# A change to a kernel

A Trainium2 kernel in raw Bass for eight cores. Each change is traced through the code before it is run; then its result is given, and at the end why.

## The inputs

From the reference program:

~~~python
D_MODEL = 1024
BATCH = 8
SEQ = 4096
DEPTH = 1
HEAD_DIM = 64
DIL_GROUPS = ((128, 1), (512, 4), (2048, 16))
DIL_HEADS = 4
DIL_WIDTH = len(DIL_GROUPS) * DIL_HEADS * HEAD_DIM
DIL_OUT = DIL_HEADS * HEAD_DIM
SWA_Q_HEADS = 16
SWA_KV_HEADS = 2
SWA_REP = SWA_Q_HEADS // SWA_KV_HEADS
SWA_WINDOW = 128
SWA_Q_WIDTH = SWA_Q_HEADS * HEAD_DIM
SWA_KV_WIDTH = SWA_KV_HEADS * HEAD_DIM
N_ALIBI_HEADS = SWA_Q_HEADS + len(DIL_GROUPS) * DIL_HEADS
ATTN_BLOCK = 128
SPLIT_SIZES = (DIL_WIDTH, DIL_WIDTH, DIL_WIDTH, SWA_Q_WIDTH, SWA_KV_WIDTH, SWA_KV_WIDTH, D_MODEL, D_MODEL)
SPLIT_POINTS = tuple(sum(SPLIT_SIZES[:i + 1]) for i in range(len(SPLIT_SIZES) - 1))
IN_COLS = sum(SPLIT_SIZES)
N_EXPERTS = 32
TOP_K = 4
D_FF = 1024
SWIGLU_LIMIT = 7.0
SWIGLU_ALPHA = 1.702
MOE_BLOCK = 128
LN_EPS = 1e-5
DEEPNORM_ALPHA = (2 * DEPTH) ** 0.25
DEEPNORM_BETA = (8 * DEPTH) ** -0.25
NEG_INF = -1e30
def setup_inputs(seed: int = 0) -> dict:
    key = jax.random.key(seed)
    ks = jax.random.split(key, 20)
    f32 = jnp.float32
    beta = DEEPNORM_BETA
    col_scale = jnp.concatenate([
        jnp.ones((2 * DIL_WIDTH,), f32), jnp.full((DIL_WIDTH,), beta, f32),
        jnp.ones((SWA_Q_WIDTH + SWA_KV_WIDTH,), f32), jnp.full((SWA_KV_WIDTH,), beta, f32),
        jnp.ones((2 * D_MODEL,), f32)])
    nrm = lambda k, shape: jax.random.normal(k, shape, f32)
    return {
        "x": nrm(ks[0], (BATCH, SEQ, D_MODEL)),
        "w_in": nrm(ks[1], (DEPTH, D_MODEL, IN_COLS)) * (D_MODEL ** -0.5) * col_scale,
        "sinks": 0.5 * nrm(ks[2], (DEPTH, SWA_Q_HEADS)),
        "w_proj_a": nrm(ks[3], (DEPTH, DIL_OUT, D_MODEL)) * (DIL_OUT ** -0.5),
        "w_proj_b": nrm(ks[4], (DEPTH, SWA_Q_WIDTH, D_MODEL)) * (SWA_Q_WIDTH ** -0.5),
        "w_out": nrm(ks[5], (DEPTH, D_MODEL, D_MODEL)) * (D_MODEL ** -0.5) * beta,
        "ln1_g": 1.0 + 0.05 * nrm(ks[6], (DEPTH, D_MODEL)),
        "ln1_b": 0.02 * nrm(ks[7], (DEPTH, D_MODEL)),
        "router_w": nrm(ks[8], (DEPTH, D_MODEL, N_EXPERTS)) * (D_MODEL ** -0.5),
        "router_b": 0.01 * nrm(ks[9], (DEPTH, N_EXPERTS)),
        "w_gate": nrm(ks[10], (DEPTH, N_EXPERTS, D_MODEL, D_FF)) * (D_MODEL ** -0.5),
        "b_gate": 0.02 * nrm(ks[11], (DEPTH, N_EXPERTS, D_FF)),
        "w_up": nrm(ks[12], (DEPTH, N_EXPERTS, D_MODEL, D_FF)) * (D_MODEL ** -0.5),
        "b_up": 0.02 * nrm(ks[13], (DEPTH, N_EXPERTS, D_FF)),
        "w_down": nrm(ks[14], (DEPTH, N_EXPERTS, D_FF, D_MODEL)) * (D_FF ** -0.5) * beta,
        "b_down": 0.02 * nrm(ks[15], (DEPTH, N_EXPERTS, D_MODEL)),
        "ln2_g": 1.0 + 0.05 * nrm(ks[16], (DEPTH, D_MODEL)),
        "ln2_b": 0.02 * nrm(ks[17], (DEPTH, D_MODEL)),
    }
~~~

## The kernel

This version passes the check below. Parts that the changes do not touch are left out, as marked.

~~~python
import numpy as np
from contextlib import ExitStack
import concourse.bass as bass
import concourse.mybir as mybir
from concourse.bass_utils import run_bass_kernel_spmd
F32 = mybir.dt.float32
BF16 = mybir.dt.bfloat16
I32 = mybir.dt.int32
U32 = mybir.dt.uint32
AF = mybir.ActivationFunctionType
ALU = mybir.AluOpType
AX = mybir.AxisListType
S = 4096
D = 1024
NT = S // 128
NCORES = 8
ALPHA = 2.0 ** 0.25
LN_EPS = 1e-5
NEG = -1.0e30
NE = 32
CAP = 640
NB = CAP // 128
SG = CAP // 2
NSLOT = NE * CAP
# ... lines 25 to 29 left out
def host_consts():
# ... lines 31 to 34 left out
    for m, (maxd, scale) in enumerate(MASKS):
# ... lines 36 to 70 left out
class Own:
    def __init__(self, sem):
        self.sem, self.n = sem, 0
    def mark(self, inst):
        inst.then_inc(self.sem, 1)
        self.n += 1
def build():
    nc = bass.Bass("TRN2", target_bir_lowering=False)
    x = nc.dram_tensor("x", [S, D], F32, kind="ExternalInput").ap()
    w_in = nc.dram_tensor("w_in", [D, IN_COLS], F32, kind="ExternalInput").ap()
# ... lines 81 to 83 left out
    out = nc.dram_tensor("out", [S, D], F32, kind="ExternalOutput").ap()
# ... lines 85 to 87 left out
    wpa_d = nc.dram_tensor("w_proj_a", [256, D], F32, kind="ExternalInput").ap()
    wpb_d = nc.dram_tensor("w_proj_b", [D, D], F32, kind="ExternalInput").ap()
    wo_d = nc.dram_tensor("w_out", [D, D], F32, kind="ExternalInput").ap()
    lnp_d = nc.dram_tensor("lnp", [128, 4 * D], F32, kind="ExternalInput").ap()
    rw_d = nc.dram_tensor("router_w", [D, 32], F32, kind="ExternalInput").ap()
    rb_d = nc.dram_tensor("rb", [128, 32], F32, kind="ExternalInput").ap()
    cst_d = nc.dram_tensor("cst", [128, 320], F32, kind="ExternalInput").ap()
    wgate_d = nc.dram_tensor("w_gate", [32, D, D], F32, kind="ExternalInput").ap()
    wup_d = nc.dram_tensor("w_up", [32, D, D], F32, kind="ExternalInput").ap()
    wdown_d = nc.dram_tensor("w_down", [32, D, D], F32, kind="ExternalInput").ap()
    bgu_d = nc.dram_tensor("bgu", [128, 512], F32, kind="ExternalInput").ap()
    bdn_d = nc.dram_tensor("b_down", [32, D], F32, kind="ExternalInput").ap()
    y32_d = nc.dram_tensor("y32_scratch", [S, D], F32, kind="ExternalOutput").ap()
    xs_d = nc.dram_tensor("xs_scratch", [NSLOT, D], BF16, kind="ExternalOutput").ap()
    ys_d = nc.dram_tensor("ys_scratch", [NSLOT + 128, D], BF16, kind="ExternalOutput").ap()
    gs_d = nc.dram_tensor("gs_scratch", [NSLOT, 1], F32, kind="ExternalOutput").ap()
    gT_d = nc.dram_tensor("gT_scratch", [32, S], F32, kind="ExternalOutput").ap()
    es = ExitStack()
    with es:
        def sb(name, shape, dt, st=es):
            return st.enter_context(nc.sbuf_tensor("sb_" + name, shape, dt))
        def ps(name, shape, dt, st=es):
            return st.enter_context(nc.psum_tensor("ps_" + name, shape, dt))
        def sem(name):
            return es.enter_context(nc.semaphore(name))
# ... lines 113 to 119 left out
        idx_all = sb("idx_all", [128, NT * 4], I32)
        gate_all = sb("gate_all", [128, NT * 4], F32)
        cst = sb("cst", [128, 320], F32)
        utri, ones_f, iota_e, ebase = cst[:, 0:128], cst[:, 128:256], cst[:, 256:288], cst[:, 288:320]
        W0 = sb("W0", [128, 8192], BF16)
        OT0 = sb("OT0", [128, 5120], BF16)
        XM = sb("XM", [128, 36864], BF16)
        xm = XM[:].rearrange("p (c t) -> p c t", c=8)
        xT, mT = xm[:, :, 512:S + 512], xm[:, :, 0:S]
        v_own = Own(sem("v_own"))
# ... lines 130 to 132 left out
        with ExitStack() as p1:
            negd = sb("negd", [128, 4, 256], F32, p1)
            QT = [sb("QT%d" % i, [128, S + 128], BF16, p1) for i in range(2)]
            KT = [sb("KT0", [128, S], BF16, p1), OT0]
            V = [sb("V%d" % i, [128, NT, 2, 65], BF16, p1) for i in range(2)]
            wq = [sb("wq%d" % i, [128, 8, 128], BF16, p1) for i in range(2)]
            wk = [sb("wk%d" % i, [128, 8, 128], BF16, p1) for i in range(2)]
            wv = [sb("wv%d" % i, [128, 8, 128], BF16, p1) for i in range(2)]
            bias = [sb("bias%d" % i, [128, 2, 512], F32, p1) for i in range(2)]
            tmp = [sb("tmp%d" % i, [128, 2, 512], F32, p1) for i in range(2)]
            PT = [sb("PT%d" % i, [128, 2, 512], BF16, p1) for i in range(4)]
            ob = [sb("ob%d" % i, [128, 4, 2, 64], BF16, p1) for i in range(2)]
            raw = [sb("raw%d" % i, [128, 2, 2, 65], F32, p1) for i in range(3)]
            den = [sb("den%d" % i, [128, 2, 2], F32, p1) for i in range(2)]
            minus = sb("minus", [128, 4, 2], F32, p1)
            with ExitStack() as p0:
                xb = [sb("xb%d" % i, [128, 4, D], BF16, p0) for i in range(2)]
                pst = [ps("pst%d" % i, [128, 1024], BF16, p0) for i in range(4)]
            nd = [sb("nd%d" % i, [128, 4, 3, 2, 65], F32, p1) for i in range(2)]
            oc = [sb("oc%d" % i, [128, 4, 2, 64], BF16, p1) for i in range(2)]
            pS = [ps("pS%d" % i, [128, 2, 512], F32, p1) for i in range(2)]
            pj = [ps("pj%d" % i, [128, 512], F32, p1) for i in range(2)]
            pO = [ps("pO%d" % i, [128, 2, 2, 65], F32, p1) for i in range(2)]
# ... lines 156 to 171 left out
        def sp_1(e):
# ... lines 173 to 175 left out
            for u in range(NU):
# ... lines 177 to 189 left out
                elif g > 0:
                    i = nd - 1
                    r = DIL[g]
                    nbs = NT // r
# ... lines 194 to 202 left out
        def pool_1(e):
# ... lines 204 to 224 left out
            def bias_of(j):
# ... lines 226 to 228 left out
                for h in range(2):
                    for kb in range(2):
                        m = e.tensor_scalar(out=bias[j % 2][:, h, kb * 256:(kb + 1) * 256], in0=negd[:, g, :],
                                            scalar1=float(slopes_of(g, p)[h]), scalar2=None, op0=ALU.mult)
                m.then_inc(s1_bias, 1)
            def sums_in(i):
                pp, t = i // 8, i % 8
                if i == 0:
                    e.wait_ge(s0_tr, NT)
# ... lines 238 to 244 left out
            def combine(i):
# ... lines 246 to 248 left out
                p_own.mark(e.tensor_tensor(out=b[:, :, 0, :, :], in0=b[:, :, 0, :, :], in1=b[:, :, 1, :, :], op=ALU.add))
                e.wait_ge(p_own.sem, p_own.n)
                p_own.mark(e.tensor_tensor(out=b[:, :, 0, :, :], in0=b[:, :, 0, :, :], in1=b[:, :, 2, :, :], op=ALU.add))
# ... lines 252 to 254 left out
                p_own.mark(e.tensor_tensor(out=b[:, :, 0, :, 64], in0=b[:, :, 0, :, 64], in1=minus[:], op=ALU.pow))
                e.wait_ge(p_own.sem, p_own.n)
                p_own.mark(e.tensor_tensor(out=oc[i % 2][:], in0=b[:, :, 0, :, 0:64],
# ... lines 258 to 263 left out
            p_own.mark(e.memset(minus[:], -1.0))
# ... lines 265 to 297 left out
        def pe_1(e):
# ... lines 299 to 308 left out
            def group(n):
# ... lines 310 to 329 left out
                else:
                    r = 1 if j < 0 else DIL[JOBS[j][0]]
                    nbs = NT // r
# ... lines 333 to 352 left out
            def values(u):
                j, t = u // 16, u % 16
                g = JOBS[j][0]
                nbs = NT // DIL[g]
# ... lines 357 to 399 left out
        def place_of(n):
# ... lines 401 to 406 left out
            dst = QT[j % 2] if kind == "Q" else KT[d]
            if r == 1:
                return dst[:, tg * 512:(tg + 1) * 512], pj[n % 2][:]
            w = 512 // r
            return (dst[:, 0:S].rearrange("p (r m) -> p r m", r=r)[:, :, tg * w:(tg + 1) * w],
                    pj[n % 2][:].rearrange("p (m r) -> p r m", r=r))
        def act_1(e):
            def take(n):
                e.wait_ge(s1_pj, n + 1)
                dst, src = place_of(n)
                e.copy(out=dst, in_=src).then_inc(s1_pja, 1)
# ... lines 418 to 449 left out
        def dve_1(e):
            def take(n):
                e.wait_ge(s1_pj, n + 1)
                dst, src = place_of(n)
                e.tensor_copy(out=dst, in_=src).then_inc(s1_pjv, 1)
            def turned(tg):
                for k in (1, 3):
                    i = tg * 4 + k
                    e.wait_ge(s0_tr, i + 1)
                    e.tensor_copy(out=xT[:, :, i * 128:(i + 1) * 128], in_=pst[k][:].rearrange("p (c t) -> p c t", c=8)).then_inc(s0_ev, 1)
            def result(u):
                p, t = JOBS[u // 16][1], u % 16
                ns = outs(u)[1]
                i = (ns - 1) // 2
                b = u % 2
                e.wait_ge(s1_pv, u + 1)
                v_own.mark(e.tensor_tensor(out=den[b][:], in0=pO[b][:, :, :, 64],
                                           in1=esink[:, p, :].unsqueeze(1).to_broadcast([128, 2, 2]), op=ALU.add))
                e.wait_ge(v_own.sem, v_own.n)
                v_own.mark(e.reciprocal(out=den[b][:], in_=den[b][:]))
                e.wait_ge(v_own.sem, v_own.n)
                if i >= 2 and t % 2 == 0:
                    e.wait_ge(d_ob[i % 2], 16 * (i // 2))
                e.tensor_tensor(out=ob[i % 2][:, t % 2 * 2:t % 2 * 2 + 2, :, :], in0=pO[b][:, :, :, 0:64],
                                in1=den[b][:].unsqueeze(3).to_broadcast([128, 2, 2, 64]), op=ALU.mult).then_inc(s1_ov, 1)
            e.wait_ge(d_ident, 16)
            e.tensor_copy(out=identb[:], in_=ident[:]).then_inc(s1_set, 1)
            turned(0)
            for tg in range(8):
                if tg + 1 < 8:
                    turned(tg + 1)
                for n in range(3 * tg, 3 * tg + 3):
                    if not by_act(n):
                        take(n)
            e.wait_ge(s1_esink, 1)
            for u in range(NU + 2):
                if u < NU:
                    j = u // 16
                    w = width(JOBS[j][0])
                    if u % 16 == 0:
                        e.wait_ge(s1_bias, j + 1)
                    e.wait_ge(s1_sc, u + 1)
                    if u >= 2:
                        e.wait_ge(s1_exp, u - 1)
                    e.tensor_tensor(out=tmp[u % 2][:, :, 0:w], in0=pS[u % 2][:, :, 0:w], in1=bias[j % 2][:, :, 0:w],
                                    op=ALU.add).then_inc(s1_add, 1)
                    for n in groups_at(u):
                        if not by_act(n):
                            take(n)
                if u >= 2 and JOBS[(u - 2) // 16][0] == 0:
# ... lines 500 to 506 stand in the diff
            return W[w][:, m * 2048:(m + 1) * 2048].rearrange("p (c f) -> p c f", c=8)
        wga, wgb, wpb = [[quarter(q, kind) for q in range(4)] for kind in range(3)]
        wpa = W0[:, 6144:8192].rearrange("p (c f) -> p c f", c=2)
        wo = W[4][:].rearrange("p (c f) -> p c f", c=8)
        oT = [OT0[:].rearrange("p (c t) -> p c t", c=10), W[3][:, 2048:7168].rearrange("p (c t) -> p c t", c=10)]
        NYB = 3
        with ExitStack() as p2:
            rw = sb("rw", [128, 8, 32], F32, p2)
            rb = sb("rb", [128, 32], F32, p2)
            ln1 = sb("ln1", [128, 2, 1024], F32, p2)
            sa = sb("sa", [128, 512], F32, p2)
            sb_ = sb("sb", [128, 512], F32, p2)
            xz = [sb("xz%d" % i, [128, D], F32, p2) for i in range(4)]
            ybf = [W[3][:, 7168:8192]] + [sb("ybf%d" % i, [128, D], BF16, p2)[:] for i in range(1, NYB)]
            yT = sb("yT", [128, 8, 128], F32, p2)
            stats = sb("stats", [128, 12], F32, p2)
            mv = [sb("mv%d" % i, [128, 4], F32, p2) for i in range(2)]
            nhalf = sb("nhalf", [128, 1], F32, p2)
            lg = sb("lg", [128, 32], F32, p2)
            top8 = sb("top8", [128, 8], F32, p2)
            idx8 = sb("idx8", [128, 8], U32, p2)
            idxf = [sb("idxf%d" % i, [128, 4], F32, p2) for i in range(2)]
            mask = sb("mask", [128, 32], F32, p2)
            slotf = sb("slotf", [128, 32], F32, p2)
            ovf = sb("ovf", [128, 32], F32, p2)
            lim = sb("lim", [128, 32], F32, p2)
            CNT = sb("CNT", [128, 32], F32, p2)
            oh = sb("oh", [128, 4, 4, 32], F32, p2)
            j4 = sb("j4", [128, 4, 32], F32, p2)
            gd = sb("gd", [128, 4, 32], F32, p2)
            gts = oh[0:32, :, :, :].rearrange("p t k x -> p (t k x)")
            slotk = sb("slotk", [128, 4, 4], F32, p2)
            okk = sb("okk", [128, 4, 4], F32, p2)
            e16 = sb("e16", [128, 4, 4], F32, p2)
            s4 = sb("s4", [128, 4], F32, p2)
            GA, GB, PA, PB, Z0, Z1, TB, CL = [ps("B%d" % i, [128, 512], F32, p2) for i in range(8)]
        d_c2, d_wpa, d_wo2 = sem("d_c2"), sem("d_wpa"), sem("d_wo2")
        d_w2 = [sem("d_w2_%d" % i) for i in range(4)]
        d_oT = [sem("d_oT%d" % i) for i in range(2)]
        d_x2 = [sem("d_x2_%d" % i) for i in range(4)]
        d_y32 = [sem("d_y32_%d" % i) for i in range(4)]
        d_xs2 = [sem("d_xs2_%d" % i) for i in range(NYB)]
        d_gs2, d_gts = sem("d_gs2"), sem("d_gts")
        s2_ga, s2_gb, s2_pa, s2_pb, s2_o, s2_rt, s2_lg, s2_ps, s2_gt = (sem("s2_" + n) for n in (
            "ga", "gb", "pa", "pb", "o", "rt", "lg", "ps", "gt"))
        s2_sa, s2_sb, s2_yTe, s2_yb, s2_e, s2_gts = (sem("s2_" + n) for n in ("sa", "sb", "yTe", "yb", "e", "gts"))
        s2_ma, s2_mb, s2_z, s2_var, s2_y, s2_mask, s2_dif, s2_clr, s2_idx, s2_gate, s2_gd = (sem("s2_" + n) for n in (
# ... lines 554 to 559 left out
        def tile_at(s, first):
            t = s - first
            return t // 2 if t >= 0 and t % 2 == 0 and t // 2 < NT else None
# ... lines 563 to 574 left out
        def pool_2w(e):
            for q in range(1, 4):
                quarter_in(e, q)
            for hf in range(2):
                hs = slice(hf * 512, (hf + 1) * 512)
# ... lines 580 to 589 left out
        def sp_2(e):
# ... lines 591 to 597 left out
            for s in range(NSLOTS):
# ... lines 599 to 602 left out
                if T is not None:
                    e.wait_ge(s2_y, T + 1)
                    e.dma_start(out=y32_d[T * 128:(T + 1) * 128, :], in_=xz[T % 4][:]).then_inc(d_y32[T % 4], 16)
                T = tile_at(s, 5)
                if T is not None:
                    x_in2(T)
                k = group_at(s, GT_AT)
                if k is not None:
                    e.wait_ge(s2_gts, k + 1)
                    e.dma_start(out=gT_d[:, k * 512:(k + 1) * 512], in_=gts).then_inc(d_gts, 16)
# ... lines 613 to 615 left out
        def pe_2(e):
# ... lines 617 to 640 left out
            def output(t):
                T, hf = t // 2, t % 2
# ... lines 643 to 648 left out
                for dc in range(8):
                    m = e.matmul(out=(Z0, Z1)[hf][:], lhsT=mT[:, dc, T * 128:(T + 1) * 128], rhs=wo[:, dc, hf * 512:(hf + 1) * 512],
                                 start=(dc == 0), stop=(dc == 7))
                m.then_inc(s2_o, 1)
            def router_tr(t):
                T, hf = t // 2, t % 2
                if hf == 0:
# ... lines 656 to 659 left out
                if k is not None:
                    e.wait_ge(s2_gts, k + 1)
                for c4 in range(4):
                    c = hf * 4 + c4
# ... lines 664 to 676 left out
            def gates_tr(k):
                e.wait_ge(s2_gd, k + 1)
                e.wait_ge(s2_yTe, min(8 * k + GT_AT - Y_AT, 2 * NT))
# ... lines 680 to 682 left out
            for s in range(NSLOTS):
# ... lines 684 to 686 left out
                if k is not None:
# ... lines 688 to 690 left out
                if 0 <= s - 8 < 2 * NT:
                    output(s - 8)
                T = tile_at(s, LOGITS_AT)
                if T is not None:
                    logits(T)
                if 0 <= s - Y_AT < 2 * NT:
                    router_tr(s - Y_AT)
                T = tile_at(s, POS_AT)
                if T is not None:
                    pos(T)
        def act_2(e):
            for s in range(NSLOTS):
                k = group_at(s, GT_AT)
                if k is not None:
# ... lines 705 to 708 left out
                if s < NSL:
                    for bank, done, dst, mine in ((GA, s2_ga, sa, s2_sa), (GB, s2_gb, sb_, s2_sb)):
# ... lines 711 to 713 left out
                        e.activation(out=dst[:], in_=bank[:], func=AF.Sigmoid).then_inc(mine, 1)
                t = s - Y_AT
                if 0 <= t < 2 * NT:
                    T, hf = t // 2, t % 2
                    e.wait_ge(s2_rt, t + 1)
                    if T >= 1 and hf == 0:
                        e.wait_ge(s2_lg, T)
                    e.copy(out=yT[:, hf * 4:(hf + 1) * 4, :], in_=TB[:].rearrange("p (c t) -> p c t", c=4)).then_inc(s2_yTe, 1)
                T = tile_at(s, CAST_AT)
                if T is not None:
# ... lines 724 to 727 left out
                if k is not None:
                    e.wait_ge(s2_dif, k + 1)
                    e.activation(out=e16[:], in_=e16[:], func=AF.Exp).then_inc(s2_e, 1)
        def dve_2(e):
            def own(inst):
                v_own.mark(inst)
                e.wait_ge(v_own.sem, v_own.n)
# ... lines 735 to 738 left out
            def choose(T):
                e.wait_ge(s2_lg, T + 1)
                own(e.tensor_tensor(out=lg[:], in0=CL[:, 0:32], in1=rb[:], op=ALU.add))
                own(e.max(out=top8[:], in_=lg[:]))
                e.tensor_scalar(out=mask[:], in0=lg[:], scalar1=top8[:, 3:4], scalar2=None, op0=ALU.is_ge).then_inc(s2_mask, 1)
                own(e.max_index(out=idx8[:], in_max=top8[:], in_values=lg[:]))
                own(e.tensor_copy(out=idxf[T % 2][:], in_=idx8[:, 0:4]))
                d = e.tensor_scalar(out=e16[:, T % 4, :], in0=top8[:, 0:4], scalar1=top8[:, 0:1], scalar2=None, op0=ALU.subtract)
                if T % 4 == 3:
                    d.then_inc(s2_dif, 1)
            def positions(T):
                e.wait_ge(s2_ps, T + 1)
                e.tensor_tensor(out=slotf[:], in0=CL[:, 32:64], in1=CNT[:], op=ALU.add)
                own(e.tensor_tensor(out=CNT[:], in0=CL[:, 64:96], in1=CNT[:], op=ALU.add))
                e.tensor_tensor(out=ovf[:], in0=slotf[:], in1=lim[:], op=ALU.is_ge).then_inc(s2_clr, 1)
            def place(T):
# ... lines 755 to 757 left out
                own(e.scalar_tensor_tensor(out=slotf[:], in0=ovf[:], scalar=1.0e6, in1=slotf[:], op0=ALU.mult, op1=ALU.add))
                own(e.tensor_tensor(out=oh[:, T % 4, :, :], in0=iota_e.unsqueeze(1).to_broadcast([128, 4, 32]),
                                    in1=idxf[T % 2][:].unsqueeze(2).to_broadcast([128, 4, 32]), op=ALU.is_equal))
                own(e.tensor_tensor(out=j4[:], in0=oh[:, T % 4, :, :], in1=slotf[:].unsqueeze(1).to_broadcast([128, 4, 32]), op=ALU.mult))
                own(e.reduce_sum(out=slotk[:, T % 4, :], in_=j4[:], axis=AX.X))
                e.tensor_scalar(out=idx_all[:, T * 4:(T + 1) * 4], in0=slotk[:, T % 4, :], scalar1=float(NSLOT), scalar2=None,
                                op0=ALU.min).then_inc(s2_idx, 1)
            def gates(k):
                ga = gate_all[:, k * 16:(k + 1) * 16].rearrange("p (t k) -> p t k", t=4)
                e.wait_ge(s2_e, k + 1)
                own(e.reduce_sum(out=s4[:], in_=e16[:], axis=AX.X))
                own(e.reciprocal(out=s4[:], in_=s4[:]))
                own(e.tensor_tensor(out=e16[:], in0=e16[:], in1=s4[:].unsqueeze(2).to_broadcast([128, 4, 4]), op=ALU.mult))
                own(e.tensor_scalar(out=okk[:], in0=slotk[:], scalar1=float(NSLOT), scalar2=None, op0=ALU.is_lt))
                e.tensor_tensor(out=ga, in0=e16[:], in1=okk[:], op=ALU.mult).then_inc(s2_gate, 1)
                e.wait_ge(s2_gate, k + 1)
                own(e.tensor_tensor(out=oh[:], in0=oh[:], in1=ga.unsqueeze(3).to_broadcast([128, 4, 4, 32]), op=ALU.mult))
# ... lines 775 to 777 left out
            def residual(t):
                T, hf = t // 2, t % 2
                hs = slice(hf * 512, (hf + 1) * 512)
                if hf == 0:
                    e.wait_ge(d_x2[T % 4], 16 * (T // 4 + 1))
                e.wait_ge(s2_o, t + 1)
                e.scalar_tensor_tensor(out=xz[T % 4][:, hs], in0=xz[T % 4][:, hs], scalar=float(ALPHA), in1=(Z0, Z1)[hf][:],
                                       op0=ALU.mult, op1=ALU.add).then_inc(s2_z, 1)
            def norm(T):
# ... lines 787 to 789 left out
                own(e.bn_stats(out=stats[:, 6:12], in_=z[:, 512:1024]))
                own(e.bn_aggr(out=m[:, 0:2], in_=stats[:, 0:12]))
                e.tensor_scalar(out=m[:, 2:3], in0=m[:, 1:2], scalar1=LN_EPS, scalar2=None, op0=ALU.add).then_inc(s2_var, 1)
                own(e.scalar_tensor_tensor(out=z[:], in0=z[:], scalar=m[:, 0:1], in1=ln1[:, 0, :],
                                           op0=ALU.subtract, op1=ALU.mult))
            for s in range(NSLOTS):
                if s == 8:
                    e.wait_ge(d_c2, 16 * 4)
                    e.tensor_copy(out=CNT[:], in_=ebase)
                    own(e.tensor_scalar(out=lim[:], in0=ebase, scalar1=float(CAP), scalar2=None, op0=ALU.add))
                Tp = tile_at(s, PLACE_AT)
                if Tp is not None:
                    positions(Tp)
                T = tile_at(s, POS_AT)
                if T is not None:
# ... lines 805 to 810 left out
                if T is not None:
# ... lines 812 to 817 left out
                if 0 <= t < 2 * NT:
# ... lines 819 to 821 left out
                if Tp is not None:
                    place(Tp)
                k = group_at(s, GATE_AT)
                if k is not None:
                    gates(k)
        def weights_out(e, n):
            e.wait_ge(s2_gate, n // 16 + 1)
            e.indirect_dma_start(
                out=gs_d[:, :], out_offset=bass.IndirectOffsetOnAxis(ap=idx_all[:, n:n + 1], axis=0),
                in_=gate_all[:, n:n + 1], in_offset=None, bounds_check=BC[0], oob_is_err=False).then_inc(d_gs2, 16)
        BC = []
        def pool_2(e):
# ... lines 834 to 836 left out
            p_own.mark(e.memset(nhalf[:], -0.5))
            e.wait_ge(p_own.sem, p_own.n)
            sent = 0
            for s in range(NSLOTS):
                T = tile_at(s, Y_AT)
                if T is not None:
# ... lines 843 to 848 left out
                                    op=ALU.add).then_inc(s2_add, 1)
                T = tile_at(s, PLACE_AT + 1)
                if T is not None:
                    e.wait_ge(s2_idx, T + 1)
                    e.wait_ge(s2_yb, T + 1)
                    for k in range(4):
                        e.indirect_dma_start(
                            out=xs_d[:, :], out_offset=bass.IndirectOffsetOnAxis(ap=idx_all[:, T * 4 + k:T * 4 + k + 1], axis=0),
                            in_=ybf[T % NYB], in_offset=None, bounds_check=bc, oob_is_err=False).then_inc(d_xs2[T % NYB], 16)
                elif s > GT_AT:
                    while sent < min(SENT, 2 * (s - GT_AT + 1)):
                        weights_out(e, sent)
                        sent += 1
                if s in (NSL - 6, NSL - 4, NSL - 2, NSL):
                    e.wait_ge(s2_pb, s)
                    if s == NSL - 6:
                        load(e, 0, wgt, wgate_d, d_wg, 0)
                    elif s == NSL - 4:
                        load(e, 0, wup, wup_d, d_wu, 0)
                    elif s == NSL - 2:
                        load(e, 0, wup, wup_d, d_wu, 1)
                    else:
                        load(e, 0, wgt, wgate_d, d_wg, 1)
            for hf in range(2):
                load(e, 0, wdn, wdown_d, d_wd, hf)
            for i in range(NYB):
                e.wait_ge(d_xs2[i], 64 * len(range(i, NT, NYB)))
        def pool_2e(e):
            for n in range(SENT, 4 * NT):
                weights_out(e, n)
        with ExitStack() as p4:
            W.append(sb("W5", [128, 8192], BF16, p4))
            bgu = sb("bgu", [128, 512], F32, p4)
            zrow = sb("zrow", [128, D], BF16, p4)
            gsl = [sb("gsl%d" % i, [128, NB], F32, p4) for i in range(3)]
            gtt = [sb("gtt%d" % i, [128, SG], F32, p4) for i in range(2)]
            sgm = [sb("sgm%d" % i, [128, SG], F32, p4) for i in range(2)]
            ubt = [sb("ubt%d" % i, [128, SG], F32, p4) for i in range(2)]
            ysb = [sb("ysb%d" % i, [128, D], BF16, p4) for i in range(4)]
            pT = [ps("pT%d" % i, [128, 1024], BF16, p4) for i in range(2)]
            pG = [ps("pG%d" % i, [128, 512], F32, p4) for i in range(2)]
            pU = [ps("pU%d" % i, [128, 512], F32, p4) for i in range(2)]
            pY = [ps("pY%d" % i, [128, 512], F32, p4) for i in range(2)]
        wgt, wup, wdn = ([W[i][:].rearrange("p (c f) -> p c f", c=8) for i in two] for two in ((0, 3), (1, 5), (2, 4)))
        xsT = [XM[:, i * 5120:(i + 1) * 5120].rearrange("p (c t) -> p c t", c=8) for i in range(2)]
        xs = [XM[:, i * 5120:(i + 1) * 5120].rearrange("p (n d) -> p n d", n=NB) for i in (2, 3)]
        hT = XM[:, 4 * 5120:5 * 5120].rearrange("p (c t) -> p c t", c=8)
# ... lines 896 to 910 stand in the diff
        def load2(e, e_, dst, src, d):
            load(e, e_, dst, src, d, 0)
            load(e, e_, dst, src, d, 1)
        def sp_3(e):
            e.dma_start(out=bgu[:], in_=bgu_d).then_inc(d_bgu, 16)
# ... lines 916 to 948 stand in the diff
                    e.dma_start(out=ys_d[n * 128:(n + 1) * 128, :], in_=ysb[n % 4][:]).then_inc(d_ys[n % 4], 16)
            for i in range(4):
                e.wait_ge(d_ys[i], 16 * (NE * NB // 4))
# ... lines 952 to 958 stand in the diff
                    e.wait_ge(s3_Te, n - 1)
                for dc in range(8):
# ... lines 961 to 972 stand in the diff
                    ss, q = slice(sgi * SG, (sgi + 1) * SG), e_ * 16 + n
                    if q >= 2:
                        e.wait_ge(s3_gt, q - 1)
                    for dc in range(8):
                        m = e.matmul(out=pG[n % 2][:, 0:SG], lhsT=wgt[par][:, dc, fc * 128:(fc + 1) * 128],
                                     rhs=xsT[par][:, dc, ss], start=(dc == 0), stop=(dc == 7))
                    m.then_inc(s3_G, 1)
                    if n == 0:
                        e.wait_ge(d_wu[par], 32 * (e_ // 2 + 1))
                    if q >= 2:
                        e.wait_ge(s3_ub, q - 1)
                    for dc in range(8):
                        m = e.matmul(out=pU[n % 2][:, 0:SG], lhsT=wup[par][:, dc, fc * 128:(fc + 1) * 128],
                                     rhs=xsT[par][:, dc, ss], start=(dc == 0), stop=(dc == 7))
                    m.then_inc(s3_U, 1)
                    if n in TURN_AT and e_ + 1 < NE:
                        turn(e_ + 1, TURN_AT.index(n))
                e.wait_ge(d_wd[par], 32 * (e_ // 2 + 1))
                for blk in range(NB):
                    n = e_ * NB + blk
                    e.wait_ge(s3_h, e_ * 16 + (8 if blk < 2 else 16))
                    for hf in range(2):
                        if n >= 1:
                            e.wait_ge(s3_ya, 2 * n - 1 + hf)
                        for fc in range(8):
                            m = e.matmul(out=pY[hf][:], lhsT=hT[:, fc, blk * 128:(blk + 1) * 128],
                                         rhs=wdn[par][:, fc, hf * 512:(hf + 1) * 512], start=(fc == 0), stop=(fc == 7))
# ... lines 1000 to 1012 stand in the diff
                    q = e_ * 16 + n
                    e.wait_ge(s3_gt, q + 1)
                    if q >= 2:
                        e.wait_ge(s3_gs, q - 1)
                    e.activation(out=sgm[n % 2][:], in_=gtt[n % 2][:], func=AF.Sigmoid, scale=1.702).then_inc(s3_sg, 1)
                    if n in TURN_AT and e_ + 1 < NE:
                        turned(e_ + 1, TURN_AT.index(n))
                e.wait_ge(d_gsl[e_ % 3], 16 * (e_ // 3 + 1))
                for blk in range(NB):
                    n = e_ * NB + blk
                    if n >= 4:
                        e.wait_ge(d_ys[n % 4], 16 * (n // 4))
                    for hf in range(2):
                        e.wait_ge(s3_Y, 2 * n + 1 + hf)
                        e.activation(out=ysb[n % 4][:, hf * 512:(hf + 1) * 512], in_=pY[hf][:], func=AF.Copy,
                                     scale=gsl[e_ % 3][:, blk:blk + 1]).then_inc(s3_ya, 1)
        def dve_3(e):
            def product(q):
                n = q % 16
                sgi, fc = n // 8, n % 8
                e.wait_ge(s3_gs, q + 1)
                e.wait_ge(s3_ub, q + 1)
                if q >= 16 and n == 0:
# ... lines 1036 to 1041 stand in the diff
            e.wait_ge(v_own.sem, v_own.n)
            for e_ in range(NE):
                for n in range(17):
                    q = e_ * 16 + n
                    if n < 16:
                        col = e_ * 8 + n % 8
                        e.wait_ge(s3_G, q + 1)
                        if q >= 2:
                            e.wait_ge(s3_h, q - 1)
                        e.tensor_scalar(out=gtt[n % 2][:], in0=pG[n % 2][:, 0:SG], scalar1=bgu[:, col:col + 1], scalar2=7.0,
                                        op0=ALU.add, op1=ALU.min).then_inc(s3_gt, 1)
                        e.wait_ge(s3_U, q + 1)
                        e.tensor_scalar(out=ubt[n % 2][:], in0=pU[n % 2][:, 0:SG], scalar1=bgu[:, 256 + col:257 + col],
# ... lines 1055 to 1060 stand in the diff
            load2(e, 1, wdn, wdown_d, d_wd)
            for e_ in range(NE):
                for n in range(16):
                    q = e_ * 16 + n
                    e.wait_ge(s3_sg, q + 1)
                    e.tensor_tensor(out=gtt[n % 2][:], in0=gtt[n % 2][:], in1=sgm[n % 2][:], op=ALU.mult).then_inc(s3_gs, 1)
                    if n == 2 and 1 <= e_ < NE - 1:
                        e.wait_ge(s3_Y, e_ * NB * 2)
                        load2(e, e_ + 1, wdn, wdown_d, d_wd)
                if e_ + 2 < NE:
                    e.wait_ge(s3_U, (e_ + 1) * 16)
                    load2(e, e_ + 2, wgt, wgate_d, d_wg)
# ... lines 1073 to 1079 stand in the diff
            ot = [sb("ot%d" % i, [128, D], F32, p5) for i in range(2)]
            stats2 = sb("stats2", [128, 12], F32, p5)
# ... lines 1082 to 1099 stand in the diff
                    e.wait_ge(s4_o, j + 1)
                    e.dma_start(out=out[j * 128:(j + 1) * 128, :], in_=ot[j % 2][:]).then_inc(d_out[j % 2], 16)
            for i in range(2):
                e.wait_ge(d_out[i], 16 * 16)
        def pool_4(e):
# ... lines 1105 to 1130 stand in the diff
                v_own.mark(inst)
                e.wait_ge(v_own.sem, v_own.n)
            def finish(i):
                mv = mv2[i % 2]
                e.wait_ge(s4_sq, i + 1)
                if i >= 1:
                    e.wait_ge(s4_o, i)
                e.reciprocal(out=mv[:, 2:3], in_=mv[:, 3:4])
                own(e.scalar_tensor_tensor(out=tn[:], in0=z2[i % 2][:], scalar=mv[:, 0:1], in1=ln2[:, 0, :],
                                           op0=ALU.subtract, op1=ALU.mult))
                if i >= 2:
                    e.wait_ge(d_out[i % 2], 16 * (i // 2))
                e.scalar_tensor_tensor(out=ot[i % 2][:], in0=tn[:], scalar=mv[:, 2:3], in1=ln2[:, 1, :],
                                       op0=ALU.mult, op1=ALU.add).then_inc(s4_o, 1)
            e.wait_ge(d_ln2, 16)
# ... lines 1146 to 1153 stand in the diff
                own(e.bn_stats(out=stats2[:, 6:12], in_=z2[i % 2][:, 512:1024]))
                own(e.bn_aggr(out=mv[:, 0:2], in_=stats2[:, 0:12]))
                e.tensor_scalar(out=mv[:, 2:3], in0=mv[:, 1:2], scalar1=LN_EPS, scalar2=None, op0=ALU.add).then_inc(s4_var, 1)
                if i >= 1:
                    finish(i - 1)
            finish(NT - 1)
        def act_4(e):
            for i in range(NT):
                mv = mv2[i % 2]
                e.wait_ge(s4_var, i + 1)
                e.activation(out=mv[:, 3:4], in_=mv[:, 2:3], func=AF.Sqrt).then_inc(s4_sq, 1)
        def tensor(e):
            pe_1(e)
            barrier(e, 1)
            pe_2(e)
            barrier(e, 2)
            pe_3(e)
            barrier(e, 3)
            pe_4(e)
        def scalar(e):
            act_1(e)
            barrier(e, 1)
            act_2(e)
            barrier(e, 2)
            act_3(e)
            barrier(e, 3)
            act_4(e)
        def vector(e):
            dve_1(e)
            barrier(e, 1)
            dve_2(e)
            barrier(e, 2)
            dve_3(e)
            barrier(e, 3)
            dve_4(e)
        def gpsimd(e):
            pool_1(e)
            barrier(e, 1)
            pool_2w(e)
            pool_2(e)
            barrier(e, 2)
            pool_2e(e)
            pool_3(e)
            barrier(e, 3)
            pool_4(e)
        def sync(e):
            sp_1(e)
# ... lines 1201 to 1207 left out
        block = es.enter_context(nc.Block())
# ... lines 1209 to 1215 left out
def kernel(**inputs):
# ... lines 1217 to 1224 left out
    lnp = np.concatenate([np.broadcast_to(f(k)[None, :], (128, D)) for k in ("ln1_g", "ln1_b", "ln2_g", "ln2_b")], axis=1)
# ... lines 1226 to 1232 left out
    cst[:, 288:320] = (np.arange(32, dtype=np.float32) * CAP)[None, :]
# ... lines 1234 to 1245 left out
~~~

## The check

Each version is built for the chip and then run in the instruction-level simulator with its race detector on. The run must end, and the outputs must be finite and agree with the reference within bounds. A version can fail by a data race, a semaphore race, a deadlock, NaN or inf, wrong values, a read of memory that it has not written, or a refusal by the build. The simulator fills memory that was never written with NaN and refuses most reads of bytes that still belong to an earlier tile.

## Change 1, to the kernel above

~~~diff
--- before.py
+++ after.py
@@ -500,7 +500,7 @@
                     result(u - 2)
         NSL = 8 * NT // 4
         pW = ExitStack()
-        W = [W0] + [sb("W%d" % i, [128, 8192], BF16, pW) for i in range(1, 5)]
+        W = [W0] + [sb("W%d" % i, [128, 8192], BF16, es if i < 3 else pW) for i in range(1, 5)]
         def quarter(q, kind):
             n = 3 * q + kind
             w, m = (0, n) if n < 3 else (1 + (n - 3) // 4, (n - 3) % 4)
@@ -896,15 +896,18 @@
         d_bgu, d_zrow = sem("d_bgu"), sem("d_zrow")
         d_wg, d_wu, d_wd = ([sem("d_%s%d" % (n, i)) for i in range(2)] for n in ("wg", "wu", "wd"))
         d_xs = [sem("d_xs%d" % i) for i in range(2)]
-        d_xsT = [sem("d_xsT%d" % i) for i in range(2)]
         d_gsl = [sem("d_gsl%d" % i) for i in range(3)]
         d_ys = [sem("d_ys%d" % i) for i in range(4)]
         s3_T, s3_Te, s3_G, s3_U, s3_Y = sem("s3_T"), sem("s3_Te"), sem("s3_G"), sem("s3_U"), sem("s3_Y")
         s3_gt, s3_sg, s3_ub, s3_gs, s3_h = (sem("s3_" + n) for n in ("gt", "sg", "ub", "gs", "h"))
         s3_ya, s3_zr = sem("s3_ya"), sem("s3_zr")
-        TURN_AT = (2, 7, 12)
-        NTB = len(TURN_AT)
-        TB0 = NTB * 128
+        d_whole, s3_split, d_yrA = sem("d_whole"), sem("s3_split"), sem("d_yrA")
+        G1, G2 = XM[0:96, 25600:29696], XM[0:96, 29696:33792]
+        B1, B2 = XM[0:96, 33792:34816], XM[0:96, 34816:35840]
+        whole, rest = XM[0:96, 35840:36864].bitcast(F32), OT0[0:96, 4096:5120].bitcast(F32)
+        yrA = [W[i][:].bitcast(F32).rearrange("p (n d) -> p n d", n=4) for i in range(3)]
+        NYA = 4 * len(yrA)
+        TURN_AT = (2, 5, 8, 11, 14)
         def load(e, e_, dst, src, d, hf):
             e.dma_start(out=dst[e_ % 2][:, hf * 4:(hf + 1) * 4, :],
                         in_=src[e_].rearrange("(dc p) f -> p dc f", p=128)[:, hf * 4:(hf + 1) * 4, :]).then_inc(d[e_ % 2], 16)
@@ -916,33 +919,35 @@
             def rows_in(e_):
                 r0 = e_ * CAP
                 if e_ >= 2:
-                    e.wait_ge(s3_T, (e_ - 1) * NTB)
-                e.dma_start(out=xs[e_ % 2][:, 0:NTB, :], in_=xs_d[r0:r0 + TB0, :].rearrange("(n p) d -> p n d", p=128)).then_inc(d_xs[e_ % 2], 16)
+                    e.wait_ge(s3_T, (e_ - 1) * NB)
+                e.dma_start(out=xs[e_ % 2], in_=xs_d[r0:r0 + CAP, :].rearrange("(n p) d -> p n d", p=128)).then_inc(d_xs[e_ % 2], 16)
                 if e_ == 0:
                     e.wait_ge(d_gs2, 64 * NT)
                 if e_ >= 3:
                     e.wait_ge(s3_ya, 2 * (e_ - 2) * NB)
                 e.dma_start(out=gsl[e_ % 3][:], in_=gs_d[r0:r0 + CAP, :].rearrange("(n p) o -> p (n o)", p=128),
                             allow_slow_non_contiguous=True).then_inc(d_gsl[e_ % 3], 16)
-            def columns_in(e_):
-                if e_ >= 2:
-                    e.wait_ge(s3_U, (e_ - 1) * 16)
-                e.dma_start_transpose(out=xsT[e_ % 2][:, :, TB0:CAP], in_=xs_d[e_ * CAP + TB0:(e_ + 1) * CAP, :]).then_inc(d_xsT[e_ % 2], 16)
-            columns_in(0)
             rows_in(0)
             rows_in(1)
-            columns_in(1)
             e.wait_ge(s3_zr, 1)
             e.dma_start(out=ys_d[NSLOT:NSLOT + 128, :], in_=zrow[:]).then_inc(d_zrow, 16)
             for e_ in range(NE):
-                if 1 <= e_ < NE - 1:
-                    columns_in(e_ + 1)
                 if e_ + 2 < NE:
                     rows_in(e_ + 2)
                 if e_ == 2:
                     e.dma_start(out=ln2.rearrange("p a d -> p (a d)"), in_=lnp_d[:, 2048:4096]).then_inc(d_ln2, 16)
-                    e.dma_start(out=bdn, in_=bdn_d).then_inc(d_bdn, 16)
-                    e.dma_start(out=gT, in_=gT_d).then_inc(d_bdn, 16)
+                c = e_ - 2
+                if 0 <= c < 10:
+                    if c >= 1:
+                        e.wait_ge(s3_split, c)
+                    src = bdn_d[:, c * 512:(c + 1) * 512] if c < 2 else gT_d[:, (c - 2) * 512:(c - 1) * 512]
+                    for k in range(3):
+                        e.dma_start(out=whole[32 * k:32 * k + 32, :], in_=src).then_inc(d_whole, 16)
+                if e_ == NE - 1:
+                    e.wait_ge(s3_U, (NE - 1) * 16)
+                    e.wait_ge(s3_Y, (NE - 1) * NB * 2)
+                    for i, dst in enumerate(yrA):
+                        e.dma_start(out=dst, in_=y32_d[i * 512:(i + 1) * 512, :].rearrange("(n p) d -> p n d", p=128)).then_inc(d_yrA, 16)
                 for blk in range(NB):
                     n = e_ * NB + blk
                     e.wait_ge(s3_ya, 2 * n + 2)
@@ -952,7 +957,7 @@
             e.wait_ge(d_zrow, 16)
         def pe_3(e):
             def turn(e_, blk):
-                n = e_ * NTB + blk
+                n = e_ * NB + blk
                 if blk == 0:
                     e.wait_ge(d_xs[e_ % 2], 16 * (e_ // 2 + 1))
                 if n >= 2:
@@ -961,12 +966,11 @@
                     m = e.transpose(out=pT[n % 2][:, dc * 128:(dc + 1) * 128],
                                     in_=xs[e_ % 2][:, blk, dc * 128:(dc + 1) * 128], identity=identb[:])
                 m.then_inc(s3_T, 1)
-            for blk in range(NTB):
+            for blk in range(NB):
                 turn(0, blk)
             for e_ in range(NE):
                 par = e_ % 2
-                e.wait_ge(s3_Te, (e_ + 1) * NTB)
-                e.wait_ge(d_xsT[par], 16 * (e_ // 2 + 1))
+                e.wait_ge(s3_Te, (e_ + 1) * NB)
                 e.wait_ge(d_wg[par], 32 * (e_ // 2 + 1))
                 for n in range(16):
                     sgi, fc = n // 8, n % 8
@@ -1000,13 +1004,13 @@
                         m.then_inc(s3_Y, 1)
         def act_3(e):
             def turned(e_, blk):
-                n = e_ * NTB + blk
+                n = e_ * NB + blk
                 e.wait_ge(s3_T, n + 1)
                 if e_ >= 2 and blk == 0:
                     e.wait_ge(s3_U, (e_ - 1) * 16)
                 e.copy(out=xsT[e_ % 2][:, :, blk * 128:(blk + 1) * 128],
                        in_=pT[n % 2][:].rearrange("p (c t) -> p c t", c=8)).then_inc(s3_Te, 1)
-            for blk in range(NTB):
+            for blk in range(NB):
                 turned(0, blk)
             for e_ in range(NE):
                 for n in range(16):
@@ -1036,6 +1040,27 @@
                     e.wait_ge(s3_Y, (q // 16) * NB * 2)
                 e.scalar_tensor_tensor(out=hT[:, fc, sgi * SG:(sgi + 1) * SG], in0=ubt[q % 2][:], scalar=-6.0,
                                        in1=gtt[q % 2][:], op0=ALU.max, op1=ALU.mult).then_inc(s3_h, 1)
+            def own(inst):
+                v_own.mark(inst)
+                e.wait_ge(v_own.sem, v_own.n)
+            def split(c):
+                e.wait_ge(d_whole, 48 * (c + 1))
+                if c < 2:
+                    p1, p2 = B1[:, c * 512:(c + 1) * 512], B2[:, c * 512:(c + 1) * 512]
+                    own(e.tensor_copy(out=p2, in_=whole))
+                    e.tensor_copy(out=p1[0:32, :], in_=p2[0:32, :])
+                    own(e.tensor_tensor(out=rest, in0=whole, in1=p2, op=ALU.subtract))
+                    e.tensor_copy(out=p1[32:64, :], in_=rest[32:64, :])
+                    own(e.tensor_copy(out=p1[64:96, :], in_=rest[64:96, :]))
+                    e.tensor_copy(out=p2[32:64, :], in_=p1[32:64, :])
+                    e.tensor_tensor(out=p1[64:96, :], in0=rest[64:96, :], in1=p1[64:96, :], op=ALU.subtract).then_inc(s3_split, 1)
+                else:
+                    p1, p2 = G1[:, (c - 2) * 512:(c - 1) * 512], G2[:, (c - 2) * 512:(c - 1) * 512]
+                    own(e.tensor_copy(out=p1, in_=whole))
+                    own(e.tensor_tensor(out=rest, in0=whole, in1=p1, op=ALU.subtract))
+                    own(e.tensor_copy(out=p2, in_=rest))
+                    e.tensor_tensor(out=p2[64:96, :], in0=rest[64:96, :], in1=p2[64:96, :], op=ALU.subtract).then_inc(s3_split, 1)
+                e.wait_ge(s3_split, c + 1)
             e.memset(zrow[:], 0.0).then_inc(s3_zr, 1)
             e.wait_ge(d_bgu, 16)
             v_own.mark(e.tensor_scalar(out=bgu[:, 256:512], in0=bgu[:, 256:512], scalar1=1.0, scalar2=None, op0=ALU.add))
@@ -1055,6 +1080,8 @@
                                         scalar2=8.0, op0=ALU.add, op1=ALU.min).then_inc(s3_ub, 1)
                     if n >= 1:
                         product(q - 1)
+                if 0 <= e_ - 2 < 10:
+                    split(e_ - 2)
         def pool_3(e):
             load2(e, 1, wgt, wgate_d, d_wg)
             load2(e, 1, wup, wup_d, d_wu)
@@ -1073,7 +1100,7 @@
                     load2(e, e_ + 2, wup, wup_d, d_wu)
         pW.close()
         with ExitStack() as p5:
-            G = [sb("G%d" % i, [128, 4, D], BF16, p5) for i in range(3)]
+            G = [sb("G%d" % i, [128, 4, D], BF16, p5) for i in range(4)]
             yr = [sb("yr%d" % i, [128, D], F32, p5) for i in range(3)]
             z2 = [sb("z2_%d" % i, [128, D], F32, p5) for i in range(2)]
             tn = sb("tn", [128, D], F32, p5)
@@ -1082,18 +1109,21 @@
             mv2 = [sb("mv2_%d" % i, [128, 4], F32, p5) for i in range(2)]
             pZ = [ps("pZ%d" % i, [128, 1024], F32, p5) for i in range(2)]
         ln2 = OT0[:, 0:4096].bitcast(F32).rearrange("p (a d) -> p a d", a=2)
-        gT = XM[0:32, 25600:33792].bitcast(F32)
-        bdn = XM[0:32, 33792:35840].bitcast(F32)
-        d_ln2, d_bdn = sem("d_ln2"), sem("d_bdn")
+        d_ln2 = sem("d_ln2")
         d_yr = [sem("d_yr%d" % i) for i in range(3)]
-        d_G = [sem("d_G%d" % i) for i in range(3)]
+        d_G = [sem("d_G%d" % i) for i in range(4)]
+        def y_of(i):
+            if i < NYA:
+                return yrA[i // 4][:, i % 4, :]
+            return yr[i % 3][:]
         d_out = [sem("d_out%d" % i) for i in range(2)]
         s4_sum, s4_z, s4_var, s4_sq, s4_o = (sem("s4_" + n) for n in ("sum", "z", "var", "sqrt", "o"))
         def sp_4(e):
+            for i in range(NYA, NYA + 3):
+                e.dma_start(out=yr[i % 3][:], in_=y32_d[i * 128:(i + 1) * 128, :]).then_inc(d_yr[i % 3], 16)
             for i in range(NT + 2):
-                if i < NT:
-                    if i >= 3:
-                        e.wait_ge(s4_z, i - 2)
+                if NYA + 3 <= i < NT:
+                    e.wait_ge(s4_z, i - 2)
                     e.dma_start(out=yr[i % 3][:], in_=y32_d[i * 128:(i + 1) * 128, :]).then_inc(d_yr[i % 3], 16)
                 if i >= 2:
                     j = i - 2
@@ -1105,26 +1135,27 @@
             bz = e.alloc_register("bz")
             e.reg_mov(bz, NSLOT)
             for i in range(NT):
-                if i >= 3:
-                    e.wait_ge(s4_sum, i - 2)
+                if i >= 4:
+                    e.wait_ge(s4_sum, i - 3)
                 for k in range(4):
                     e.indirect_dma_start(
-                        out=G[i % 3][:, k, :], out_offset=None, in_=ys_d[:, :],
+                        out=G[i % 4][:, k, :], out_offset=None, in_=ys_d[:, :],
                         in_offset=bass.IndirectOffsetOnAxis(ap=idx_all[:, i * 4 + k:i * 4 + k + 1], axis=0),
-                        bounds_check=bz, oob_is_err=False).then_inc(d_G[i % 3], 16)
+                        bounds_check=bz, oob_is_err=False).then_inc(d_G[i % 4], 16)
         def pe_4(e):
-            e.wait_ge(d_bdn, 32)
+            e.wait_ge(s3_split, 10)
             for i in range(NT):
                 if i >= 2:
                     e.wait_ge(s4_z, i - 1)
                 for hf in range(2):
-                    e.matmul(out=pZ[i % 2][:, hf * 512:(hf + 1) * 512], lhsT=gT[:, i * 128:(i + 1) * 128],
-                             rhs=bdn[:, hf * 512:(hf + 1) * 512], start=True, stop=False)
+                    for tab, b in ((G1, B1), (G2, B2)):
+                        e.matmul(out=pZ[i % 2][:, hf * 512:(hf + 1) * 512], lhsT=tab[:, i * 128:(i + 1) * 128],
+                                 rhs=b[:, hf * 512:(hf + 1) * 512], start=(tab is G1), stop=False)
                     if hf == 0:
-                        e.wait_ge(d_G[i % 3], 64 * (i // 3 + 1))
+                        e.wait_ge(d_G[i % 4], 64 * (i // 4 + 1))
                     for k in range(4):
                         m = e.matmul(out=pZ[i % 2][:, hf * 512:(hf + 1) * 512], lhsT=identb[:],
-                                     rhs=G[i % 3][:, k, hf * 512:(hf + 1) * 512], start=False, stop=(k == 3))
+                                     rhs=G[i % 4][:, k, hf * 512:(hf + 1) * 512], start=False, stop=(k == 3))
                 m.then_inc(s4_sum, 1)
         def dve_4(e):
             def own(inst):
@@ -1146,8 +1177,11 @@
             for i in range(NT):
                 mv = mv2[i % 2]
                 e.wait_ge(s4_sum, i + 1)
-                e.wait_ge(d_yr[i % 3], 16 * (i // 3 + 1))
-                e.scalar_tensor_tensor(out=z2[i % 2][:], in0=yr[i % 3][:], scalar=float(ALPHA), in1=pZ[i % 2][:],
+                if i < NYA:
+                    e.wait_ge(d_yrA, 16 * 3)
+                else:
+                    e.wait_ge(d_yr[i % 3], 16 * ((i - NYA) // 3 + 1))
+                e.scalar_tensor_tensor(out=z2[i % 2][:], in0=y_of(i), scalar=float(ALPHA), in1=pZ[i % 2][:],
                                        op0=ALU.mult, op1=ALU.add).then_inc(s4_z, 1)
                 e.wait_ge(s4_z, i + 1)
                 e.bn_stats(out=stats2[:, 0:6], in_=z2[i % 2][:, 0:512])
~~~

### Trace

1. The diff, in order.
- `W`: W1 and W2 go from `pW` to `es`.
- Phase 3 setup: `d_xsT` and `NTB` go. New semaphores are `d_whole`, `s3_split`, `d_yrA`. New views are G1, G2, B1, B2 and `whole` on XM, `rest` on OT0, and `yrA` on W0..W2. `TURN_AT` has five entries.
- `sp_3`: `rows_in` fetches all five blocks, `columns_in` goes, the `bdn`/`gT` loads become ten `whole` pieces, and `yrA` loads at the last expert.
- `pe_3`/`act_3`: NTB becomes NB and the `d_xsT` wait goes.
- `dve_3`: `own` and `split`, run for experts 2..11.
- Phase 4: four G buffers, `y_of`, new `yr` counts, and bf16 bias matmuls with K=96.

2. Lifetimes of W. W1 and W2 are allocated after p1 has closed and before W3 and W4, so they keep their order below `pW`. `pW.close()` now frees only W3 and W4, so p5 cannot land on W0..W2. Does phase 4 fit? W0..W2 take 49152 bytes, OT0 10240, XM 73728, G 32768, `yr` 12288, `z2` 8192, `tn` 4096 and `ot` 8192, which is 198656. `cst`, `idx_all` and `gate_all` add 2304 and the rest shown is small. The Trainium skill's SBUF page gives about 208 KiB (212992 bytes) usable. Lines 113-119 are left out, but more than 11 KB is spare. Phases 2 and 3 hold the same total as before.

3. Views on XM. xsT takes columns 0..10240, xs 10240..20480 and hT 20480..25600. G1 is 25600..29696, G2 ..33792, B1 ..34816, B2 ..35840 and `whole` ..36864, which is 512 fp32. `rest` uses OT0 4096..5120, above ln2's 0..4096. Nothing overlaps.

4. Row loads and turns. `rows_in(2)` waits `s3_T` >= 5, so expert 0's five blocks have been read; `rows_in(31)` waits 150, experts 0..29, and its predecessor in that buffer is 29. `turn` index n uses pT[n%2] and waits `s3_Te` >= n-1, the eviction of n-2. `turned(2,0)` waits `s3_U` >= 16, so expert 0's reads of xsT[0] are done. PE starts an expert with `e.wait_ge(s3_Te, (e_ + 1) * NB)`, which now covers all 640 columns, including those the removed `d_xsT` covered.

5. Can the turns deadlock? PE at n=5 of expert e emits turn index 1 of e+1, needing the eviction two turns back. ACT evicts after its sigmoid at the same n; that needs `s3_gt`, which needs only G already issued. The fifth turn is at n=14, and ACT passes it before its Y copies. PE's next wait on `s3_Te` comes after the Y matmuls. No cycle.

6. Unwritten rows of xs_d. Blocks 3 and 4 (rows 384..639 of an expert) now go through the PE transpose against `identb`, where the old code used the DMA transpose. About 512 tokens are expected per expert, so the last rows of many experts get no scatter. If those bytes are NaN and the simulator multiplies by the identity, valid columns of block 4, or 3, would be spoiled, where the DMA transpose kept them apart. The old version already read all 640 rows into matmuls, ran activations on them and read the equally sparse gs_d. Whether left-out lines or the host give those bytes a finite start is not shown. The Trainium skill's TensorE page describes `out = in.T @ identity` in a transpose mode, and does not say how NaN passes. This stays an open risk, not a demonstrated fault.

7. The `whole` pieces. SP at expert 2 issues three DMAs to partitions 0, 32 and 64, 48 increments. DVE's `split(0)` waits 48. At expert 3 SP waits `s3_split` >= 1, then overwrites `whole`; split(0)'s reads of it are over. For c=9 the wait is 480, all 30 DMAs. The full sum is required each time, and no DMA of the next piece starts earlier, so increments cannot be confused. Source columns end at gT_d 4096 and bdn_d 1024.

8. Does split block the pipeline? DVE ends expert e waiting for piece e-2. SP issues it on entering iteration e, after the outputs of e-1, which need `s3_ya` of e-1 only. `rows_in(e+2)` before it needs turns of expert e and `s3_ya` of e-1. SP's wait for the previous split is at the end of DVE's expert e-1. None of these needs DVE past expert e.

9. Split's values. For b: p2 is b1 in all 96 rows; p1 rows 0..31 b1, rows 32..63 b2, rows 64..95 first b2 and then `rest - b2`, b3; p2 rows 32..63 become b2. For g: G1 is g1 everywhere, G2 is g2 in rows 0..63 and g3 in 64..95. The two matmuls sum g1b1+g1b2+g1b3+g2b1+g2b2+g3b1, near fp32 precision.

10. Same-engine order in split. `p2[32:64]` reads p1[32:64], written by an unmarked copy; the following `own` on the next DVE instruction waits for a later completion. The Trainium skill's PSUM page calls the VectorE queue strict FIFO, and the increment is on a later instruction, so the copy has finished. `rest` and p2 writes are each waited before they are read. Two-input operands start in the same quadrant (0 or 64), so the vector page's hang clause does not apply. The tail `e.wait_ge(s3_split, c + 1)` guards the reuse of `rest`.

11. `yrA`. At expert 31 SP waits `s3_U` >= 496 and `s3_Y` >= 310: experts 0..30 complete. Expert 31 is odd and uses W3, W5, W4, so W0, W1, W2 are idle; the last loads into them were for expert 30, consumed already. No loader has an expert 32. y32_d was written in phase 2; its last completion waits would lie in lines 613-615, left out. Tile i is rows i*128, found at yrA[i//4][:, i%4], which matches "(n p) d".

12. Phase 4 counts. G: at i=4 Pool waits `s4_sum` >= 1, tile 0; at i=31 it waits 28, tile 27. PE waits 64*(i//4+1), four gathers each. `yr`: tiles 12..14 fill slots 0..2; at i=15 SP waits `s4_z` >= 13, so tile 12 has been read. DVE for 15 waits 32 on `d_yr[0]`; for 31, slot 1 has (31-12)//3+1 = 7 loads: 13,16,...,31. The output wait at i=15 is `s4_o` >= 14, given by DVE's i=14. No cycle.

13. PE operands: lhsT [96,128] and rhs [96,512], bf16, from partition 0, into one 2 KiB bank. `tab is G1` sets start only on the first, and the group closes at k=3. `e.wait_ge(s3_split, 10)` covers every piece of all four tables. Two open halves of pZ occupy separate banks.

14. Weighing. No race, cycle, space fault or value error follows from the printed lines. The riskiest new access is the `yrA` load into live weight buffers, closed by `e.wait_ge(s3_Y, (NE - 1) * NB * 2)` with the `s3_U` wait. The remaining doubt is unwritten xs_d rows entering the PE transpose, which would show as NaN. The forecast is a pass.

Verdict before the run: it passes the check (chance of passing: 75 in 100).

### Result

The version passed the check. It also gave the right result on a Trainium2 chip.

## Why change 1 passed

A near version read memory that it had not written, or went out of bounds:

~~~text
RuntimeError: Attempt to read data for sbuf tensor sb_kept1 (id: 102) accessed memory that's potentially conflicting with
  - sb_W1 (line 108, 
~~~

From that version to this one:

~~~diff
--- before.py
+++ after.py
@@ -501,5 +501,5 @@
         NSL = 8 * NT // 4
         pW = ExitStack()
-        W = [W0] + [sb("W%d" % i, [128, 8192], BF16, pW) for i in range(1, 5)]
+        W = [W0] + [sb("W%d" % i, [128, 8192], BF16, es if i < 3 else pW) for i in range(1, 5)]
         def quarter(q, kind):
             n = 3 * q + kind
@@ -1101,5 +1101,4 @@
         pW.close()
         with ExitStack() as p5:
-            kept = [sb("kept%d" % i, [128, 8192], BF16, p5) for i in range(1, 3)]
             G = [sb("G%d" % i, [128, 4, D], BF16, p5) for i in range(4)]
             yr = [sb("yr%d" % i, [128, D], F32, p5) for i in range(3)]
@@ -1116,5 +1115,5 @@
         def y_of(i):
             if i < NYA:
-                return (W0, kept[0], kept[1])[i // 4][:].bitcast(F32)[:, i % 4 * 1024:(i % 4 + 1) * 1024]
+                return yrA[i // 4][:, i % 4, :]
             return yr[i % 3][:]
         d_out = [sem("d_out%d" % i) for i in range(2)]
~~~

The easiest place to break was the new `yrA`: twelve tiles of `y32_d` are loaded into W0, W1 and W2 during the last expert and read only in phase 4, after `pW.close()`. The line that keeps them valid is `es if i < 3 else pW`: W1 and W2 belong to the outer stack, so only W3 and W4 are freed and the p5 buffers cannot take those bytes. `return yrA[i // 4][:, i % 4, :]` then reads them under the tensors that the DMAs wrote.

The near version kept W1 and W2 in `pW` and let p5 allocate `kept` over that space. The bytes were written under W1 and read under `kept1`; the message names `sb_kept1` in conflict with `sb_W1`. Likely the reader is the `scalar_tensor_tensor` with `in0=y_of(i)` at i = 4, where `kept[0]` first appears. The deciding rule is the simulator's, given by the check and the message: most reads of bytes that still belong to an earlier tensor are refused, and this one was. What the near version would do on a chip is not shown.

In time, the load is safe because SP waits `s3_U` >= 496 and `s3_Y` >= 310, while expert 31 uses W3, W5 and W4.

The trace in hindsight. The forecast was right. Step 2 decided it, with "p5 cannot land on W0..W2"; step 11 added the waits before the load. One phrase is false: step 5, "needs only G already issued". The `s3_gt` instruction also follows `e.wait_ge(s3_h, q - 1)`, so it needs earlier products, hence earlier U and Pool results; the matmuls behind them precede the turn in PE's order, and the conclusion stands. Step 13's "Two open halves" is inexact: the group of `hf` 0 closes at `stop=(k == 3)` before `hf` 1 opens its own, so the two are never open together. Step 14 closes the `yrA` access by timing waits alone; its lifetime rests on step 2.

Step 6 left NaN in unscattered `xs_d` rows open, and step 11 rested on lines 613-615, left out. The pass shows that the outputs were finite and that no race was reported, and the chip run gave the right result; it does not show what the unscattered rows held.

To carry over. When data loaded into a buffer in one phase is read in the next, check that the buffer's own allocation outlives the read and that the read uses the same tensor; a new tensor over the freed bytes does not inherit them in the simulator.
